# A change to a kernel

A Trainium2 kernel in Tile for eight cores. Each change is traced through the code before it is run; then its result is given, and at the end why.

## The inputs

From the reference program:

~~~python
D_MODEL = 2048
BATCH = 1
SEQ = 256
DEPTH = 1
EPS = 1e-6
D_MIX = D_MODEL
D_CONV = D_MIX // 4
CONV_WIDTH = 31
D_GLA = D_MIX // 2
GLA_HEADS = 4
GLA_DK = D_GLA // 2 // GLA_HEADS
GLA_DV = D_GLA // GLA_HEADS
GLA_KEY = GLA_HEADS * GLA_DK
GLA_RANK = 16
GLA_GATE_NORMALIZER = 16.0
GLA_CHUNK = 64
D_FOX = D_MIX - D_CONV - D_GLA
FOX_HEADS = 4
FOX_DH = D_FOX // FOX_HEADS
FOX_BLOCK = 128
IN_SPLITS = (D_CONV, D_CONV, GLA_KEY, GLA_KEY, D_GLA, D_GLA, GLA_RANK, D_FOX, D_FOX, D_FOX, FOX_HEADS)
D_IN = 2 * D_CONV + 2 * GLA_KEY + 2 * D_GLA + GLA_RANK + 3 * D_FOX + FOX_HEADS
N_GROUPS = 4
EXPERTS_PER_GROUP = 8
D_EXPERT = D_MODEL // 4
TOP_K_INNER = 2
kernel_name = 'hymba_style_conv_gla_fox_hmoe'
_drawn_inputs = setup_float32
def setup_float32(seed: int = 0) -> dict:
    key = jax.random.key(0)
    ks = jax.random.split(key, 24)
    f32 = jnp.float32
    nrm = lambda k, shape, s: jax.random.normal(k, shape, f32) * s
    L = DEPTH
    return {
        'x': nrm(ks[0], (BATCH, SEQ, D_MODEL), 1.0),
        'norm1_g': 1.0 + nrm(ks[1], (L, D_MODEL), 0.02),
        'w_in': nrm(ks[2], (L, D_MODEL, D_IN), D_MODEL ** -0.5),
        'conv_w': nrm(ks[3], (L, CONV_WIDTH, D_CONV), CONV_WIDTH ** -0.5),
        'conv_b': nrm(ks[4], (L, D_CONV), 0.01),
        'conv_ln_g': 1.0 + nrm(ks[5], (L, D_CONV), 0.02),
        'conv_ln_b': nrm(ks[6], (L, D_CONV), 0.01),
        'gla_w2': nrm(ks[7], (L, GLA_RANK, GLA_KEY), GLA_RANK ** -0.5),
        'gla_b2': nrm(ks[8], (L, GLA_KEY), 0.01),
        'gla_norm_g': 1.0 + nrm(ks[9], (L, GLA_DV), 0.02),
        'fox_f_b': 2.0 + nrm(ks[10], (L, FOX_HEADS), 0.5),
        'w_out': nrm(ks[11], (L, D_MIX, D_MODEL), D_MIX ** -0.5),
        'norm2_g': 1.0 + nrm(ks[12], (L, D_MODEL), 0.02),
        'router_group_w': nrm(ks[13], (L, D_MODEL, N_GROUPS), D_MODEL ** -0.5),
        'router_group_b': nrm(ks[14], (L, N_GROUPS), 0.01),
        'router_expert_w': nrm(ks[15], (L, N_GROUPS, D_MODEL, EXPERTS_PER_GROUP), D_MODEL ** -0.5),
        'router_expert_b': nrm(ks[16], (L, N_GROUPS, EXPERTS_PER_GROUP), 0.01),
        'ffn_w_gate': nrm(ks[17], (L, N_GROUPS, EXPERTS_PER_GROUP, D_MODEL, D_EXPERT), D_MODEL ** -0.5),
        'ffn_w_up': nrm(ks[18], (L, N_GROUPS, EXPERTS_PER_GROUP, D_MODEL, D_EXPERT), D_MODEL ** -0.5),
        'ffn_w_down': nrm(ks[19], (L, N_GROUPS, EXPERTS_PER_GROUP, D_EXPERT, D_MODEL), D_EXPERT ** -0.5),
        'final_norm_g': 1.0 + nrm(ks[20], (D_MODEL,), 0.02),
    }
def setup_float32(seed=0):
    import zlib
    import numpy as np
    out = dict(_drawn_inputs(seed))
    spreads = {}
    factors = {'conv_b': 5.547,
     'conv_ln_g': 17.144,
     'conv_ln_b': 34.989,
     'gla_b2': 24.744,
     'gla_norm_g': 13.041,
     'router_group_b': 14.442,
     'router_expert_b': 14.041,
     'final_norm_g': 8.21,
     'fox_f_b': 3.196,
     'norm2_g': 4.461}
    for name, (base, spread) in spreads.items():
        noise = np.random.default_rng([zlib.crc32(name.encode()), seed]).standard_normal(out[name].shape)
        drawn = base * np.exp(spread * noise) if base else spread * noise
        out[name] = __import__('jax').numpy.asarray(drawn.astype(out[name].dtype))
    for name, factor in factors.items():
        out[name] = (out[name] * factor).astype(out[name].dtype)
    return out
def setup_inputs():
    return {k: jnp.asarray(v).astype(jnp.bfloat16) for k, v in setup_float32(0).items()}
~~~

## The kernel

This version passes the check below. Parts that the changes do not touch are left out, as marked.

~~~python
from contextlib import ExitStack
from concourse import mybir
import concourse.bass as bass
F32 = mybir.dt.float32
F16 = mybir.dt.float16
BF = mybir.dt.bfloat16
I32 = mybir.dt.int32
ALU = mybir.AluOpType
ACTF = mybir.ActivationFunctionType
AX = mybir.AxisListType
ET = mybir.EngineType
EPS = 1e-6
GROUPS = [list(range(8))]
ALL8 = ("core_a", "core_b", "hbm")
BIG = 1e30
CAP = 64
NW, NL = 6, 3
OUTSTANDING = 4
def input_shard_spec():
    ex = (None, ("core_a", "core_b"), "hbm", None, None)
    return {"w_out": (None, ALL8, None), "ffn_w_gate": ex, "ffn_w_up": ex, "ffn_w_down": ex}
def kernel(tc, ins, outs):
    nc = tc.nc
    V, A, G, PE, SP = nc.vector, nc.scalar, nc.gpsimd, nc.tensor, nc.sync
    out = outs[0]
    pid = nc.partition_id()
    role = (pid // 2 + 1) // 2
    def ts2(eng, o, i, s1, s2, op0, op1):
        return eng.tensor_scalar(out=o, in0=i, scalar1=s1, scalar2=s2, op0=op0, op1=op1)
    with ExitStack() as st, nc.allow_low_precision(reason="0/1 sums and fp16 values"):
        cst = st.enter_context(tc.sbuf_pool(name="cst", bufs=1))
        wts = st.enter_context(tc.sbuf_pool(name="wts", bufs=NW))
        mid = st.enter_context(tc.sbuf_pool(name="mid", bufs=1))
        psp = st.enter_context(tc.psum_pool(name="psp", bufs=8))
        def bank(dt=F32):
            return psp.tile([128, 512 if dt == F32 else 1024], dt, name="bk", tag="bk")
        compute = {e: role for e in (ET.PE, ET.Activation, ET.DVE, ET.Pool)}
        tc.switch_hint(compute, 3, "role")
        mhalf = cst.tile([128, 2], F32, name="mhalf")
        G.memset(mhalf[:], -0.5)
        def dep(a, b, cls):
            a, b = (getattr(x, "ins", x) for x in (a, b))
            tc.add_manual_dep(a, b.name, mybir.DependencyInfo(cls, mybir.DependencyReason.DATA), reason="order")
        def order_after(a, b):
            dep(a, b, mybir.DependencyClass.NoSync)
        def rsq(o):
            return G.tensor_tensor(out=o, in0=o, in1=mhalf[0:o.shape[0], 0:o.shape[1]], op=ALU.pow)
        early = tc.sbuf_pool(name="early", bufs=1)
        ep = early.__enter__()
        xt = ep.tile([128, 2, 2048], BF, name="xt")
        for i in range(2):
            (A if i else SP).dma_start(out=xt[:, i, :], in_=ins["x"][0, i * 128:(i + 1) * 128, :])
        pa = cst.tile([20, 128], BF, name="pa")
        SP.dma_start(out=pa[0:16, :], in_=ins["norm1_g"][0].rearrange("(k p) -> k p", p=128))
        cwa = ep.tile([31, 512], BF, name="cwa")
        w2a = ep.tile([16, 512], BF, name="w2a")
        pb = cst.tile([30, 128], BF, name="pb")
        fb = cst.tile([1, 4], BF, name="fb")
        def row_params(names, r0):
            for name, n in names:
                SP.dma_start(out=pb[r0:r0 + n, :], in_=ins[name][0].rearrange("(k p) -> k p", p=128))
                r0 += n
        w0 = ep.tile([128, 16, 256], BF, name="w0")
        w1 = ep.tile([128, 16, 256], BF, name="w1")
        w2 = ep.tile([128, 16, 256], BF, name="w2")
        w3 = ep.tile([128, 16, 16], BF, name="w3")
        win = ins["w_in"][0]
        def snap(v, hi):
            return SP.snap(nc.s_assert_within(v, 0, hi, skip_runtime_bounds_check_because="a function of the core index, in range for all 8"))
        def wl(dst, off):
            n = dst.shape[2]
            SP.dma_start(out=dst, in_=win[:, bass.ds(snap(off, 5652 - n), n)].rearrange("(k p) c -> p k c", p=128))
        me = SP.partition_id()
        ph, h2 = snap(me % 2, 1), snap(me // 2, 3)
        rr = snap((h2 + 1) // 2, 2)
# ... lines 76 to 79 left out
        wl(w0[:, :, 128:256], oq + 128 + 384 * gla)
        SP.dma_start(out=cwa[:], in_=ins["conv_w"][0])
        SP.dma_start(out=pa[16:20, :], in_=ins["gla_b2"][0].rearrange("(k p) -> k p", p=128))
        SP.dma_start(out=w2a[:], in_=ins["gla_w2"][0])
        wl(w0[:, :, 0:128], oq)
        row_params((("conv_b", 4), ("conv_ln_g", 4), ("conv_ln_b", 4), ("gla_norm_g", 2)), 0)
        SP.dma_start(out=fb[:], in_=ins["fox_f_b"][:, :])
        b5 = snap(512 + 256 * me, 4096)
        wl(w1[:], b5 + 1024 * rr + 528 * fox)
        row_params((("norm2_g", 16),), 14)
        wl(w2[:], b5 + 2048 * rr - 1008 * fox)
        wo = mid.tile([128, 2, 2048], BF, name="wo", tag="m8", bufs=3)
        SP.dma_start(out=wo[:], in_=ins["w_out"][0].rearrange("(k p) c -> p k c", p=128))
        wrg = cst.tile([128, 4, 16], BF, name="wrg")
        wre = cst.tile([128, 4, 4, 32], BF, name="wre")
        rbb = cst.tile([32, 36], BF, name="rbb")
        g2r = cst.tile([128, 4, 4], BF, name="g2r")
        fgb = cst.tile([128, 512], BF, name="fgb")
# ... lines 98 to 105 left out
        def sdma(o, i):
            d = SP.dma_start(out=o, in_=i)
            if len(hist) >= OUTSTANDING:
                dep(d, hist[-OUTSTANDING], mybir.DependencyClass.Sync)
            hist.append(d)
            if small and len(hist) > 2:
                o, i = small.pop(0)
                SP.dma_start(out=o, in_=i)
        def load_w(t, idx):
            if idx < 8:
                src, c0, width = (wg_d, wu_d)[idx // 4], 0, 512
            else:
                src, c0, width = wd_d, 512 * (idx - 8), 512 if idx < 11 else 256
            step = 1024 // width
            for c in range(0, 512, width):
                for kk in range(4):
                    r0 = 128 * kk + (512 * (idx % 4) if idx < 8 else 0)
                    for e in range(0, 4, step):
                        sdma(t[:, 4 * kk + e:4 * kk + e + step, c:c + width], src[e:e + step, r0:r0 + 128, c0 + c:c0 + c + width].rearrange("e p c -> p e c"))
        W = []
        for idx in range(NW):
            t = wts.tile([128, 16, 512], BF, name="wt", tag="wt")
            load_w(t, idx)
            W.append(t)
        ones = cst.tile([128, 128], F32, name="ones")
        V.memset(ones[:], 1.0)
        mean_w = cst.tile([128, 1], F32, name="mean_w")
        V.memset(mean_w[:], 1.0 / 512)
        idf = cst.tile([128, 128], F32, name="idf")
        G.affine_select(out=idf[:], in_=ones[:], pattern=[[-1, 128]], compare_op=ALU.is_equal, fill=0.0, base=0, channel_multiplier=1)
        idh = cst.tile([128, 128], F16, name="idh")
        V.tensor_copy(idh[:], idf[:])
        idb = cst.tile([128, 128], BF, name="idb")
        V.tensor_copy(idb[:], idf[:])
        pidv = nc.vector.partition_id()
        selx = cst.tile([128, 2, 32], BF, name="selx")
# ... lines 142 to 144 left out
        sel = cst.tile([128, 2, 32], F16, name="sel")
# ... lines 146 to 148 left out
        tj = cst.tile([128, 32], F32, name="tj")
        V.tensor_reduce(out=tj[:], in_=idf[:].rearrange("p (j t) -> p t j", j=4), axis=AX.X, op=ALU.add)
        zt = cst.tile([128, 512], BF, name="zt")
        G.memset(zt[:], 0.0)
        last_pe = [None]
        def keep_warm(n):
            b = bank()
            for _ in range(n):
                d = PE.matmul(b[:], zt[:, 0:128], zt[:], start=True, stop=True)
                if last_pe[0] is not None:
                    order_after(d, last_pe[0])
                last_pe[0] = d
        own = cst.tile([128, 1], F32, name="own")
        V.tensor_reduce(out=own[:], in_=selx[:, 0, :], axis=AX.X, op=ALU.add)
        hT = ep.tile([128, 16, 256], F16, name="hT")
        sq = hT[:].rearrange("p k t -> p (k t)").rearrange("p (i d) -> p i d", i=2)
        ss = cst.tile([128, 2, 2], F32, name="ss")
        rs1 = cst.tile([128, 2], F32, name="rs1")
        dgx = cst.tile([128, 2, 128], F16, name="dgx")
        paf = cst.tile([128, 20], F32, name="paf")
# ... lines 169 to 171 left out
        for i in range(2):
# ... lines 173 to 181 left out
            for k in range(16):
                PE.matmul(bks[k // 2][:, 256 * (k % 2) + 128 * i:256 * (k % 2) + 128 * i + 128], xt[:, i, 128 * k:128 * k + 128], dgx[:, i, :], start=True, stop=True)
        for b in range(8):
            v = bks[b][:].rearrange("p (k t) -> p k t", k=2)
            if b % 2 == 0:
                V.tensor_tensor(out=hT[:, 2 * b:2 * b + 2, :], in0=v, in1=g1f[:, 2 * b:2 * b + 2].unsqueeze(2).to_broadcast([128, 2, 256]), op=ALU.mult)
            else:
                for kk in range(2):
                    A.mul(hT[:, 2 * b + kk, :], v[:, kk, :], g1f[:, 2 * b + kk:2 * b + kk + 1])
        xo = cst.tile([128, 512], BF, name="xo")
        bx = bank()
        for i in range(2):
            for j in range(4):
                PE.matmul(bx[32 * j:32 * j + 32, :], selx[:, i, :], xt[:, i, 512 * j:512 * j + 512], start=(i == 0), stop=(i == 1), tile_position=(0, 32 * j))
        A.copy(xo[:], bx[:])
        pcf = cst.tile([128, 8], F32, name="pcf")
        pbf = cst.tile([128, 30], F32, name="pbf")
        g2f = pbf[:, 14:30]
        def late_params():
            bt = bank(BF)
            PE.transpose(bt[:, 0:30], pb[:], idb[0:30, 0:30])
            V.tensor_copy(pbf[:], bt[:, 0:30])
        ut = cst.tile([128, 128], F32, name="ut")
        G.affine_select(out=ut[:], in_=ones[:], pattern=[[1, 128]], compare_op=ALU.is_gt, fill=0.0, base=0, channel_multiplier=-1)
        iot = cst.tile([128, 2, 4, 32], F16, name="iot")
        G.iota(iot[:], pattern=[[32, 2], [0, 4], [1, 32]], base=0, channel_multiplier=0, allow_small_or_imprecise_dtypes=True)
        rsc = cst.tile([128, 2], F32, name="rsc")
        stt = mid.tile([128, 4], F32, name="stt")
        G.memset(stt[:], 0.0)
        mix = mid.tile([128, 2, 256], F16, name="mix")
        stall = mid.tile([128, 8, 4], F32, name="stall")
        yc = ep.tile([128, 2, 256], F32, name="yc")
        def proj_cm(dst, w, c0, n):
            for k in range(16):
                PE.matmul(dst, w[:, k, c0:c0 + n], hT[:, k, :], start=(k == 0), stop=(k == 15))
        def proj_tm(dst, w):
            for i in range(2):
                for k in range(16):
                    PE.matmul(dst[:, 256 * i:256 * i + 256], hT[:, k, 128 * i:128 * i + 128], w[:, k, :], start=(k == 0), stop=(k == 15))
        def conv_arm():
            with tc.sbuf_pool(name="c1", bufs=1) as c1:
                cwr = c1.tile([31, 256], BF, name="cwr")
                V.tensor_copy(cwr[:], cwa[:, bass.ds((pidv % 2) * 256, 256)])
                cwT = c1.tile([128, 2, 31], BF, name="cwT")
                bt = bank(BF)
                for c in range(2):
                    PE.transpose(bt[:, 32 * c:32 * c + 31], cwr[:, 128 * c:128 * c + 128], idb[0:31, 0:31])
                V.tensor_scalar(out=cwT[:], in0=bt[:, 0:64].rearrange("p (c w) -> p c w", c=2)[:, :, 0:31], scalar1=0.5, scalar2=None, op0=ALU.mult)
                dg = c1.tile([128, 2, 31, 128], BF, name="dg")
                for c in range(2):
                    (V if c == 0 else G).tensor_tensor(out=dg[:, c], in0=idb[:].unsqueeze(1).to_broadcast([128, 31, 128]),
                                                       in1=cwT[:, c].unsqueeze(2).to_broadcast([128, 31, 128]), op=ALU.mult)
                th = c1.tile([128, 2, 256], F32, name="th")
                up = c1.tile([128, 2, 286], F16, name="up")
# ... lines 236 to 247 left out
                ysq = c1.tile([128, 2, 256], F32, name="ysq")
                st0 = c1.tile([128, 4], F32, name="st0")
                bs = [None, None]
                def stats(c):
                    bs[c] = bank()
                    for i in range(2):
                        for s_, src in enumerate((yc, ysq)):
                            last_pe[0] = PE.matmul(bs[c][:, 2 * i + s_:2 * i + s_ + 1], src[:, c, 128 * i:128 * i + 128], mean_w[:], start=True, stop=True)
                for c in range(2):
                    by = bank()
                    for w in range(31):
                        PE.matmul(by[:, 0:256], dg[:, c, w, :], up[:, c, w:w + 256], start=(w == 0), stop=(w == 30))
                        if c == 1 and w == 15:
                            stats(0)
                            V.tensor_copy(st0[:], bs[0][:, 0:4])
# ... lines 263 to 267 left out
        def conv_end():
            with tc.sbuf_pool(name="c2", bufs=1) as c2:
                pch = c2.tile([128, 4], F32, name="pch")
                V.tensor_scalar(out=pch[:], in0=pcf[:, 2:6], scalar1=0.5, scalar2=None, op0=ALU.mult)
                s4 = c2.tile([128, 2, 2], F32, name="s4")
                V.tensor_reduce(out=s4[:].rearrange("p i s -> p (i s)"), in_=stall[:].rearrange("p r f -> p f r"), axis=AX.X, op=ALU.add)
                bb = bank()
                for i in range(2):
                    PE.matmul(bb[:, 128 * i:128 * i + 128], s4[:, i, 0:1].to_broadcast([128, 128]), idf[:], start=True, stop=True)
                keep_warm(2)
                m2 = c2.tile([128, 2], F32, name="m2")
# ... lines 279 to 285 left out
                for i in range(2):
                    PE.matmul(br[:, 128 * i:128 * i + 128], m2[:, i:i + 1].to_broadcast([128, 128]), idf[:], start=True, stop=True)
                keep_warm(8)
                ysg = c2.tile([128, 2, 256], F32, name="ysg")
# ... lines 290 to 296 left out
        def gla_arm():
            with tc.sbuf_pool(name="gl", bufs=1) as gl:
                msk = gl.tile([128, 2, 64], F32, name="msk")
                G.memset(msk[:], 0.0)
                G.affine_select(out=msk[0:64, 0, :], in_=ones[0:64, 0:64], pattern=[[1, 64]], compare_op=ALU.is_ge, fill=0.0, base=0, channel_multiplier=-1)
                G.affine_select(out=msk[64:128, 1, :], in_=ones[64:128, 0:64], pattern=[[1, 64]], compare_op=ALU.is_ge, fill=0.0, base=0, channel_multiplier=-1)
                rst = gl.tile([128, 4, 64], F32, name="rst")
                G.memset(rst[:], 1.0)
# ... lines 305 to 307 left out
                alt = gl.tile([16, 256], F16, name="alt")
# ... lines 309 to 311 left out
                w2g = gl.tile([16, 128], BF, name="w2g")
                V.tensor_copy(w2g[:], w2a[:, bass.ds((pidv + 2) % 4 * 128, 128)])
                V.tensor_copy(pcf[:, 0:1], paf[:, bass.ds(16 + (pidv + 2) % 4, 1)])
                PE.matmul(bz[:, 0:256], w2g[:], alt[:], start=True, stop=True)
                proj_cm(bqk[:, 256:512], w0, 128, 128)
                za = gl.tile([128, 256], F32, name="za")
                zm = gl.tile([128, 256], F32, name="zm")
# ... lines 319 to 323 left out
                cum = gl.tile([128, 4, 64], F32, name="cum")
                V.tensor_tensor_scan(cum[:].rearrange("p n c -> p (n c)"), rst[:].rearrange("p n c -> p (n c)"), zm[:], 0.0, ALU.mult, ALU.add)
                ec = gl.tile([128, 4, 64], F32, name="ec")
                ei = gl.tile([128, 4, 64], F32, name="ei")
                ke = gl.tile([128, 4, 64], F32, name="ke")
# ... lines 329 to 333 left out
                qd = gl.tile([128, 256], F32, name="qd")
                ki = gl.tile([128, 256], F32, name="ki")
                ked = gl.tile([128, 256], F16, name="ked")
# ... lines 337 to 343 left out
                vt = gl.tile([128, 2, 256], F16, name="vt")
# ... lines 345 to 348 left out
                ket = gl.tile([128, 2, 128], F16, name="ket")
                A.copy(ket[:], bk[:, 0:256].rearrange("p (i c) -> p i c", i=2))
                bat = bank()
                for i in range(2):
                    PE.matmul(bat[:, 128 * i:128 * i + 128], ki[:, 128 * i:128 * i + 128], qd[:, 128 * i:128 * i + 128], start=True, stop=True)
                att = gl.tile([128, 2, 128], F16, name="att")
                V.tensor_tensor(out=att[:], in0=bat[:, 0:256].rearrange("p (i c) -> p i c", i=2),
# ... lines 356 to 358 left out
                S = [None]
                for n in range(3):
                    bkv = bank()
                    r = 64 * (n % 2)
                    PE.matmul(bkv[:, 0:256], ket[r:r + 64, n // 2, :], vt[r:r + 64, n // 2, :], start=True, stop=True)
                    s = gl.tile([128, 256], F32, name=f"s{n}")
                    if n == 0:
                        V.tensor_copy(s[:], bkv[:, 0:256])
                    else:
                        V.scalar_tensor_tensor(out=s[:], in0=S[n][:], scalar=ec[:, n, 63:64], in1=bkv[:, 0:256], op0=ALU.mult, op1=ALU.add)
                    S.append(s)
                th = gl.tile([128, 2, 256], F32, name="th")
                gs = gl.tile([128, 2, 256], F32, name="gs")
# ... lines 372 to 375 left out
                osq = gl.tile([128, 2, 256], F32, name="osq")
                bo = [bank(), bank()]
                bss = bank()
                for c in range(2):
                    for i in range(2):
                        o0 = 128 * i
                        PE.matmul(bo[c][:, o0:o0 + 128], vt[:, i, 128 * c:128 * c + 128], att[:, i, :], start=True, stop=True)
                        for b in range(2):
                            n = 2 * i + b
                            if n == 0:
                                continue
                            PE.matmul(bo[c][:, o0 + 64 * b:o0 + 64 * b + 64], S[n][:, 128 * c:128 * c + 128], qd[:, 64 * n:64 * n + 64],
                                      start=False, stop=True, skip_group_check=True)
                    V.scalar_tensor_tensor(out=mix[:, c], in0=gs[:, c], scalar=pbf[:, 12 + c:13 + c], in1=bo[c][:, 0:256], op0=ALU.mult, op1=ALU.mult)
                    A.activation(osq[:, c], bo[c][:, 0:256], ACTF.Square, scale=1.0 / 16)
# ... lines 391 to 395 left out
        def fox_arm():
            with tc.sbuf_pool(name="fx", bufs=1) as fx:
                one2 = fx.tile([2, 256], F32, name="one2")
                G.memset(one2[:], 1.0)
                one1 = fx.tile([1, 256], F16, name="one1")
                G.memset(one1[:], 1.0)
                hsel = fx.tile([2, 2, 128], F32, name="hsel")
                V.tensor_copy(hsel[:], idf[0:2, 0:2].unsqueeze(2).to_broadcast([2, 2, 128]))
                mneg = fx.tile([128, 128], BF, name="mneg")
                G.memset(mneg[:], 0.0)
                G.affine_select(out=mneg[:], in_=mneg[:], pattern=[[-1, 128]], compare_op=ALU.is_ge, fill=-BIG, base=0, channel_multiplier=1)
                bq, bkk, bvv = bank(), bank(), bank()
                for c in (1, 0):
                    proj_cm(bq[:, 256 * c:256 * c + 256], w0, 128 * c, 128)
                fb2 = fx.tile([1, 2], BF, name="fb2")
# ... lines 411 to 415 left out
                fa = fx.tile([2, 256], F32, name="fa")
                fm = fx.tile([2, 256], F32, name="fm")
# ... lines 418 to 422 left out
                nF = fx.tile([2, 256], F32, name="nF")
                V.tensor_tensor_scan(nF[:], one2[:], fm[:], 0.0, ALU.mult, ALU.add)
                qT = fx.tile([128, 2, 256], F16, name="qT")
# ... lines 426 to 428 left out
                kT = fx.tile([128, 2, 256], F16, name="kT")
# ... lines 430 to 443 left out
                for i in range(2):
                    n = 128 * (i + 1)
                    for h in range(2):
                        mx = fx.tile([128, 1], F32, name=f"mx{h}{i}")
                        V.tensor_reduce(out=mx[:], in_=scs[h, i], axis=AX.X, op=ALU.max, negate=True)
                        pe_ = fx.tile([128, 256], F32, name=f"pe{h}{i}")
                        sm = fx.tile([128, 1], F32, name=f"sm{h}{i}")
                        A.activation(pe_[:, 0:n], scs[h, i], ACTF.Exp, bias=mx[:], accum_out=sm[:])
                        V.reciprocal(sm[:], sm[:])
                        p_ = fx.tile([128, 256], F16, name=f"ph{h}{i}")
                        V.tensor_scalar(out=p_[:, 0:n], in0=pe_[:, 0:n], scalar1=sm[:], scalar2=None, op0=ALU.mult)
                        phs[h, i] = p_
                vt = fx.tile([128, 2, 256], F16, name="vt")
# ... lines 457 to 465 left out
                pT = fx.tile([128, 6, 128], F16, name="pT")
# ... lines 467 to 474 left out
        wr = cst.tile([128, 16, 36], F32, name="wr")
        def router_weights(after):
            g2q = g2r[:].rearrange("p j c -> p (j c)")
            srcs = [(0, 4, wrg[:])] + [(4 + 8 * g, 8, wre[:, g]) for g in range(4)]
            for c, n, src in srcs:
                d = G.tensor_tensor(out=wr[:, :, c:c + n], in0=src.rearrange("p j (c e) -> p (j c) e", c=4), in1=g2q.unsqueeze(2).to_broadcast([128, 16, n]), op=ALU.mult)
                dep(d, after, mybir.DependencyClass.Sync)
        part = mid.tile([128, 4, 2, 512], F16, name="part", tag="m8", bufs=3)
        recv = mid.tile([128, 4, 2, 512], F16, name="recv", tag="m8", bufs=3)
        with tc.collective(replica_groups=GROUPS, shared_outs=[stall[:], recv[:]], sems=3, stream="st") as cc:
            def stats_exchange():
                inc = cc.remote_dma_broadcast_einops(stall[:], stt[:], remote_sem=cc.sems[0], repeat="R p f -> S p R f")
                cc.wait_inc(cc.sems[0], inc, acquire=[stall[:]])
            def project_out(scaled):
                for half in range(2):
                    for j in (2 * half, 2 * half + 1):
                        for i in range(2):
                            b = bank()
                            for kt in range(2):
                                PE.matmul(b[:], mix[:, kt, 128 * i:128 * i + 128], wo[:, kt, 512 * j:512 * j + 512], start=(kt == 0), stop=(kt == 1))
                            if i == 0 and scaled:
                                last_v = V.tensor_scalar(out=part[:, j, i, :], in0=b[:], scalar1=rsc[:, 0:1], scalar2=None, op0=ALU.mult)
                            elif i == 0:
                                last_v = V.tensor_copy(part[:, j, i, :], b[:])
                            elif scaled:
                                A.mul(part[:, j, i, :], b[:], rsc[:, 1:2])
                            else:
                                A.copy(part[:, j, i, :], b[:])
                    fl = lambda t: t[:, 2 * half:2 * half + 2].rearrange("p j i f -> p (j i f)")
                    inc = cc.remote_dma_broadcast_einops(fl(recv), fl(part), remote_sem=cc.sems[1 + half], rearrange="R (S a) x -> S (R a) x", sizes=dict(a=16))
                    cc.wait_inc(cc.sems[1 + half], inc, acquire=[recv[:, 2 * half:2 * half + 2]])
                router_weights(last_v)
            for r in tc.Switch(compute, 3, hint="role"):
                if r == 0:
                    conv_arm()
                    stats_exchange()
                    conv_end()
                else:
                    stats_exchange()
                    (gla_arm if r == 1 else fox_arm)()
                project_out(r == 1)
        early.__exit__(None, None, None)
        def alltoall(dst, src, stream):
            with tc.collective(replica_groups=GROUPS, shared_outs=[dst], sems=1, stream=stream) as cc:
                inc = cc.remote_dma_broadcast_einops(dst, src, remote_sem=cc.sems[0], rearrange="R (S a) x -> S (R a) x", sizes=dict(a=16))
                cc.wait_inc(cc.sems[0], inc, acquire=[dst])
        def allgather(dst, src, stream):
            with tc.collective(replica_groups=GROUPS, shared_outs=[dst], sems=1, stream=stream) as cc:
                inc = cc.remote_dma_broadcast_einops(dst, src, remote_sem=cc.sems[0], repeat="R (i a) d -> S (R a) i d", sizes=dict(a=16))
                cc.wait_inc(cc.sems[0], inc, acquire=[dst])
        keep_warm(16)
        late = st.enter_context(tc.sbuf_pool(name="late", bufs=1, reuse_waits="tile"))
        for idx in range(NW, NW + NL):
            t = late.tile([128, 16, 512], BF, name=f"wl{idx}")
            load_w(t, idx)
            W.append(t)
        x1f = late.tile([128, 512], F32, name="x1f")
        x1h = late.tile([128, 512], F16, name="x1h")
        xT = late.tile([128, 4, 128], F32, name="xT")
        scr = xT[:].rearrange("p c t -> p (c t)")
        ssj = late.tile([128, 1], F32, name="ssj")
        b = bank()
        for j in range(4):
            PE.matmul(b[32 * j:32 * j + 32, :], idb[:, 32 * j:32 * j + 32], xo[:], start=True, stop=False, tile_position=(0, 32 * j))
        for half in range(2):
            for i in range(2):
                for j in (2 * half, 2 * half + 1):
                    PE.matmul(b[32 * j:32 * j + 32, :], sel[:, i, :], recv[:, j, i, :], start=False, stop=(i == 1), tile_position=(0, 32 * j))
        keep_warm(5)
        V.tensor_copy(x1f[:], b[:])
        A.copy(x1h[:], b[:])
        A.activation(scr, b[:], ACTF.Square, scale=2048 ** -0.5, accum_out=ssj[:])
        rx = mid.tile([128, 8, 512], F16, name="rx", tag="m8", bufs=3)
        def gather_rows(dst, src, stream):
            with tc.collective(replica_groups=GROUPS, shared_outs=[dst], sems=1, stream=stream) as cc:
                inc = cc.remote_dma_broadcast_einops(dst, src, remote_sem=cc.sems[0], repeat="R (q a) f -> S (R a) q f", sizes=dict(a=16))
                cc.wait_inc(cc.sems[0], inc, acquire=[dst])
        gather_rows(rx[:], x1h[:], "ag")
        NM = 40
        meta = late.tile([32, NM], F32, name="meta")
        G.memset(meta[:], 0.0)
        for h in range(2):
            bt = bank()
            for c in range(2):
                PE.transpose(bt[:, 128 * c:128 * c + 128], x1f[:, 2 * h + c::4], idf[:])
            (A.copy if h else V.tensor_copy)(xT[:, 2 * h:2 * h + 2], bt[:, 0:256].rearrange("p (k t) -> p k t", k=2))
        bl = bank()
        PE.matmul(bl[0:32, 36:37], tj[:], ssj[:], start=True, stop=True)
        rstd = meta[:, 36:37]
        ts2(V, rstd, bl[0:32, 36:37], EPS, None, ALU.add, ALU.bypass)
# ... lines 565 to 569 left out
        lj = late.tile([128, 36], F32, name="lj")
        V.tensor_copy(lj[:], bl[:, 0:36])
        bl = bank()
        PE.matmul(bl[0:32, 0:36], tj[:], lj[:], start=True, stop=True)
        keep_warm(26)
        lg = late.tile([32, 36], F32, name="lg")
        V.scalar_tensor_tensor(out=lg[:], in0=bl[0:32, 0:36], scalar=rstd, in1=rbb[:], op0=ALU.mult, op1=ALU.add)
        sm = late.tile([32, 16], F32, name="smr")
        V.tensor_reduce(out=sm[:, 0:1], in_=lg[:, 0:4], axis=AX.X, op=ALU.max)
        gp = late.tile([32, 4], F32, name="gp")
        ts2(V, gp[:], lg[:, 0:4], sm[:, 0:1], -BIG, ALU.is_lt, ALU.mult)
        ge = late.tile([32, 4], F32, name="ge")
        ts2(V, sm[:, 5:6], sm[:, 0:1], -1.0, None, ALU.mult, ALU.bypass)
        A.activation(ge[:], lg[:, 0:4], ACTF.Exp, bias=sm[:, 5:6], accum_out=sm[:, 1:2])
        el = late.tile([32, 4, 8], F32, name="el")
        V.tensor_tensor(out=el[:], in0=lg[:, 4:36].rearrange("p (g e) -> p g e", g=4), in1=gp[:].unsqueeze(2).to_broadcast([32, 4, 8]), op=ALU.add)
        elf = el[:].rearrange("p g e -> p (g e)")
        t8 = late.tile([32, 8], F32, name="t8")
        V.max(t8[:], elf)
        ts2(V, sm[:, 2:3], t8[:, 0:1], -1.0, None, ALU.mult, ALU.bypass)
        ee = late.tile([32, 32], F32, name="ee")
# ... lines 591 to 596 left out
        rm = late.tile([128, 2, NM], F32, name="rm")
        allgather(rm[:], meta[:], "agm")
        cw = late.tile([128, 2, 4], F32, name="cw")
        mk = late.tile([128, 2, 4], F32, name="mk")
        V.tensor_scalar(out=mk[:], in0=rm[:, :, bass.ds(pidv * 4, 4)], scalar1=0.0, scalar2=None, op0=ALU.is_gt)
        bp = bank()
        PE.matmul(bp[:, 0:8], ut[:], mk[:].rearrange("p i e -> p (i e)"), start=True, stop=True)
        PE.matmul(bp[:, 4:8], ones[:], mk[:, 0, :], start=False, stop=True, skip_group_check=True)
        V.tensor_copy(cw[:], rm[:, :, bass.ds(pidv * 4, 4)])
        bc = bank()
        PE.matmul(bc[0:1, 0:8], ones[:, 0:1], mk[:].rearrange("p i e -> p (i e)"), start=True, stop=True)
        pos = late.tile([128, 2, 4], F32, name="pos")
        ts2(V, pos[:], mk[:], -1024.0, 1024.0, ALU.mult, ALU.add)
        V.tensor_tensor(out=pos[:], in0=pos[:], in1=bp[:, 0:8].rearrange("p (i e) -> p i e", i=2), op=ALU.add)
        oh = late.tile([128, 2, 2, 4, 32], F16, name="oh")
        ohr = late.tile([128, 2, 256], F16, name="ohr")
        for i in range(2):
            V.tensor_tensor(out=oh[:, i], in0=iot[:], in1=pos[:, i, :].unsqueeze(1).unsqueeze(3).to_broadcast([128, 2, 4, 32]), op=ALU.is_equal)
            V.tensor_scalar(out=ohr[:, i, :], in0=oh[:, i].rearrange("p a e s -> p (a e s)"), scalar1=rm[:, i, 36:37], scalar2=None, op0=ALU.mult)
        xg = part[:].rearrange("p j i f -> p (j i f)").rearrange("p (k n) -> p k n", k=16)
        for q in range(8):
# ... lines 618 to 622 left out
            if q % 2 == 0:
                V.tensor_tensor(out=xg[:, 2 * q:2 * q + 2, :], in0=b[:].rearrange("p (k n) -> p k n", k=2),
                                in1=g2f[:, 2 * q:2 * q + 2].unsqueeze(2).to_broadcast([128, 2, 256]), op=ALU.mult)
            else:
                for kk in range(2):
                    A.mul(xg[:, 2 * q + kk, :], b[:, 256 * kk:256 * kk + 256], g2f[:, 2 * q + kk:2 * q + kk + 1])
        cmx = late.tile([1, 6], F32, name="cmx")
        cov = late.tile([1, 1], I32, name="cov")
        V.tensor_reduce(out=cmx[:, 0:4], in_=bc[0:1, 0:8].rearrange("p (i e) -> p e i", i=2), axis=AX.X, op=ALU.add)
        V.tensor_reduce(out=cmx[:, 4:5], in_=cmx[:, 0:4], axis=AX.X, op=ALU.max)
        V.tensor_scalar(out=cov[:], in0=cmx[:, 4:5], scalar1=float(CAP), scalar2=None, op0=ALU.is_gt)
        ov_engines = (ET.PE, ET.Activation, ET.DVE, ET.Pool, ET.SP)
        over = nc.values_load(cov[0:1, 0:1], engines=list(ov_engines), min_val=0, max_val=1)
        for i in range(2):
            V.tensor_tensor(out=oh[:, i], in0=oh[:, i], in1=cw[:, i, :].unsqueeze(1).unsqueeze(3).to_broadcast([128, 2, 4, 32]), op=ALU.mult)
        ohT = late.tile([128, 2, 2, 128], F16, name="ohT")
# ... lines 639 to 648 left out
        for idx in range(NW + NL, 12):
            t = wts.tile([128, 16, 512], BF, name="wt", tag="wt")
            load_w(t, idx)
            W.append(t)
        bt = bank(F16)
        for p in range(2):
            for i in range(2):
                PE.transpose(bt[:, 256 * p + 128 * i:256 * p + 128 * i + 128], oh[:, i, p].rearrange("t e s -> t (e s)"), idh[:])
        V.tensor_copy(ohT[:].rearrange("q p i t -> q (p i t)"), bt[:, 0:512])
        hT = late.tile([128, 2, 4, 128], F16, name="hTe")
        bt = bank(F16)
        for p in range(2):
            sg = tmp.tile([128, 512], F32, name="sg", tag="sg")
            A.activation(sg[:], bg[p][:], ACTF.Silu)
            h = tmp.tile([128, 512], F16, name="hh", tag="hh")
            V.tensor_tensor(out=h[:], in0=sg[:], in1=bu[p][:], op=ALU.mult)
            for fc in range(4):
                PE.transpose(bt[:, 512 * p + 128 * fc:512 * p + 128 * fc + 128], h[:, 128 * fc:128 * fc + 128], idh[:])
            keep_warm(4 if p == 0 else 2)
            (A.copy if p else V.tensor_copy)(hT[:, p].rearrange("f c s -> f (c s)"), bt[:, 512 * p:512 * p + 512])
        def overflow():
            with tc.sbuf_pool(name="ovp", bufs=1) as op:
                xa = recv[:].rearrange("p j i f -> p (j i f)").rearrange("p (k t) -> p k t", k=16)
                ha = part[:].rearrange("p j i f -> p (j i f)").rearrange("p (m t) -> p m t", m=16)
                dg = op.tile([128, 2, 128], F16, name="dg")
                cwo = op.tile([128, 2, 4], F16, name="cwo")
                mo = op.tile([128, 2, 4], F32, name="mo")
                V.tensor_scalar(out=mo[:], in0=pos[:], scalar1=float(CAP), scalar2=None, op0=ALU.is_ge)
                V.tensor_tensor(out=cwo[:], in0=mo[:], in1=cw[:], op=ALU.mult)
                for i in range(2):
                    V.tensor_scalar(out=dg[:, i, :], in0=idh[:], scalar1=rm[:, i, 36:37], scalar2=None, op0=ALU.mult)
                for k in range(16):
                    b = bank()
                    for i in range(2):
                        PE.matmul(b[:, 128 * i:128 * i + 128], rx[:, 2 * (k // 4) + i, 128 * (k % 4):128 * (k % 4) + 128], dg[:, i, :], start=True, stop=True)
                    V.tensor_scalar(out=xa[:, k, :], in0=b[:, 0:256], scalar1=g2f[:, k:k + 1], scalar2=None, op0=ALU.mult)
                for e in range(4):
                    bcw = bank()
                    for i in range(2):
                        PE.matmul(bcw[:, 128 * i:128 * i + 128], cwo[:, i, e:e + 1].to_broadcast([128, 128]), idh[:], start=True, stop=True)
                    cb = op.tile([128, 256], F32, name="cb", tag="cb")
                    V.tensor_copy(cb[:], bcw[:, 0:256])
                    acc = []
                    for src in (wg_d, wu_d):
                        bb = [bank() for _ in range(2)]
                        for half in range(2):
                            for fc in range(2):
                                for kq in range(4):
                                    wp = tmp.tile([128, 4, 128], BF, name="wp", tag="hh")
                                    f0 = 256 * half + 128 * fc
                                    G.dma_start(out=wp[:], in_=src[e].rearrange("(k p) c -> p k c", p=128)[:, 4 * kq:4 * kq + 4, f0:f0 + 128])
                                    for kk in range(4):
                                        k = 4 * kq + kk
                                        PE.matmul(bb[half][:, 256 * fc:256 * fc + 256], wp[:, kk, :], xa[:, k, :], start=(k == 0), stop=(k == 15))
                        acc.append(bb)
                    for half in range(2):
                        so = tmp.tile([128, 2, 256], F32, name="so", tag="sg")
                        A.activation(so[:], acc[0][half][:].rearrange("p (c t) -> p c t", c=2), ACTF.Silu)
                        V.tensor_tensor(out=so[:], in0=so[:], in1=cb[:].unsqueeze(1).to_broadcast([128, 2, 256]), op=ALU.mult)
                        V.tensor_tensor(out=ha[:, 4 * e + 2 * half:4 * e + 2 * half + 2, :], in0=so[:], in1=acc[1][half][:].rearrange("p (c t) -> p c t", c=2), op=ALU.mult)
                for j in range(4):
                    bb = [bank() for _ in range(2)]
                    for m in range(16):
                        wp = tmp.tile([128, 512], BF, name="wq", tag="hh")
                        G.dma_start(out=wp[:], in_=wd_d[m // 4][128 * (m % 4):128 * (m % 4) + 128, 512 * j:512 * j + 512])
                        for i in range(2):
                            PE.matmul(bb[i][:], ha[:, m, 128 * i:128 * i + 128], wp[:], start=(m == 0), stop=(m == 15))
                    for i in range(2):
                        r = rx[:, 2 * j + i, :]
                        V.scalar_tensor_tensor(out=r, in0=r, scalar=own[:], in1=bb[i][:], op0=ALU.mult, op1=ALU.add)
        zall = wts.tile([128, 8, 512], F16, name="zall", tag="wt")
        rf = late.tile([32, 2], F32, name="rf")
        rfa = late.tile([128, 2, 1], F32, name="rfa")
        late_w = late.tile([1, 1], BF, name="late_w")
        ss2 = late.tile([128, 2], F32, name="ss2")
        G.memset(ss2[:], 0.0)
        junk = late.tile([128, 2, 1], F32, name="junk")
        ccs = []
        def send(dst, src, n, **pattern):
            cc = ccs[0]
            inc = cc.remote_dma_broadcast_einops(dst, src, remote_sem=cc.sems[n], sizes=dict(a=16), **pattern)
            cc.wait_inc(cc.sems[n], inc, acquire=[dst])
        chunks = [(0, 0, 512), (1, 0, 512), (2, 0, 512), (3, 0, 256), (3, 256, 256)]
        def gather_chunk(js, n):
            send(zall[:, 2 * js[0]:2 * js[-1] + 2, :], x1h[32 * js[0]:32 * js[-1] + 32, :], n, repeat="R (q a) d -> S (R a) q d")
        def reduce_chunk(js, c0, w):
            bz = bank()
            r, c = slice(32 * js[0], 32 * js[-1] + 32), slice(c0, c0 + w)
            for i in range(2):
                for j in js:
                    PE.matmul(bz[32 * j:32 * j + 32, 0:w], sel[:, i, :], recv[:, j, i, c], start=(i == 0), stop=(i == 1), tile_position=(0, 32 * j))
            ops = [lambda: A.activation(scr[r, c], bz[r, 0:w], ACTF.Square, scale=2048 ** -0.5, accum_out=ss2[r, c0 // 256:c0 // 256 + 1]),
                   lambda: V.tensor_tensor(out=x1h[r, c], in0=bz[r, 0:w], in1=fgb[r, c], op=ALU.mult)]
            for op in ops[::-1] if js[0] == 0 else ops:
                op()
        def finish():
            send(junk[:], ss2[0:32, 0:1], 8, repeat="R (i a) d -> S (R a) i d")
            for n, (j, c0, w) in enumerate(chunks):
                c = slice(c0, c0 + w)
                last = n == len(chunks) - 1
                by = [bank(), bank()]
                for fc in range(4):
                    for p in range(2):
                        for e in range(4):
                            PE.matmul(by[p][32 * e:32 * e + 32, 0:w], hT[:, p, fc, 32 * e:32 * e + 32], W[8 + j][:, 4 * fc + e, c],
                                      start=(fc == 0), stop=(fc == 3), tile_position=(0, 32 * e))
                ys = []
                for p in range(2):
                    y = tmp.tile([128, 512], F16, name="ysb", tag=f"ysb{p}")
                    (V.tensor_copy if p and last else A.copy)(y[:, 0:w], by[p][:, 0:w])
                    ys.append(y)
                for i in range(2):
                    b = bank()
                    r = rx[:, 2 * j + i, c]
                    on_act = last and i == 1
                    if on_act:
                        PE.matmul(b[:, 0:w], idh[:], r, start=True, stop=False)
                    for p in range(2):
                        PE.matmul(b[:, 0:w], ohT[:, p, i, :], ys[p][:, 0:w], start=(p == 0 and not on_act), stop=(p == 1))
                    if on_act:
                        A.copy(part[:, j, i, c], b[:, 0:w])
                    else:
                        V.tensor_tensor(out=part[:, j, i, c], in0=b[:, 0:w], in1=r, op=ALU.add)
                if n == 0:
                    G.tensor_copy(late_w[:], W[11][0:1, 7, 256:257])
                if n == 1:
                    flat = lambda t: t[:, 0:2].rearrange("p j i f -> p (j i f)")
                    send(flat(recv), flat(part), 0, rearrange="R (S a) x -> S (R a) x")
                elif n > 1:
                    send(recv[:, j, :, c], part[:, j, :, c], n - 1, rearrange="R (S a) i f -> S (R a) i f")
            for js in ((0, 1), (2,)):
                reduce_chunk(js, 0, 512)
                gather_chunk(js, 4 + js[0] // 2)
            reduce_chunk((3,), 0, 256)
            reduce_chunk((3,), 256, 256)
            bl = bank()
            for n in range(2):
                PE.matmul(bl[0:32, 0:1], tj[:], ss2[:, n:n + 1], start=(n == 0), stop=(n == 1))
            ts2(V, rf[:, 0:1], bl[0:32, 0:1], EPS, None, ALU.add, ALU.bypass)
            send(rfa[:], rf[:, 0:1], 6, repeat="R (i a) d -> S (R a) i d")
            gather_chunk((3,), 7)
            rsq(rfa[:, :, 0])
            fo = part[:].bitcast(BF)
            for i in range(2):
                for h in range(2):
                    src, dst = zall[:, 4 * h + i:4 * h + 4:2, :], fo[:, 2 * h:2 * h + 2, i]
                    if i and h:
                        A.mul(dst, src, rfa[:, i])
                    else:
                        V.tensor_scalar(out=dst, in0=src, scalar1=rfa[:, i], scalar2=None, op0=ALU.mult)
                    (A if h else SP).dma_start(out=out[0, 128 * i:128 * i + 128, 1024 * h:1024 * h + 1024].rearrange("p (j f) -> p j f", j=2), in_=dst)
        with tc.collective(replica_groups=GROUPS, shared_outs=[recv[:], zall[:], rfa[:], junk[:]], sems=9, stream="fin") as cc:
            ccs.append(cc)
            for r in tc.Switch({e: over for e in ov_engines}, 2):
                if r == 0:
                    V.tensor_scalar(out=rx[:], in0=rx[:], scalar1=own[:], scalar2=None, op0=ALU.mult)
                else:
                    overflow()
                finish()
~~~

## The check

Each version is built for the chip and then run in the instruction-level simulator with its race detector on. The run must end, and the outputs must be finite and agree with the reference within bounds. A version can fail by a data race, a semaphore race, a deadlock, NaN or inf, wrong values, a read of memory that it has not written, or a refusal by the build. The simulator fills memory that was never written with NaN and refuses most reads of bytes that still belong to an earlier tile. Tile gives a tile its slot at its first write; tiles of one tag take their slots in the order in which the code first writes them, while other ready work may be reordered; a deadlock over slots is found when the kernel is built. The race detector takes semaphore waits and drains, with what follows from them, as order. Queue order serves between TensorE's matmuls and transposes, except in the row-tile case below; on another engine it does not order a compute instruction's write after an earlier compute instruction's read, whatever the distance. It also counts as data races, when nothing orders them, two engines on one PSUM bank and 32-partition quadrant, reads included; two matmuls from different row tiles of one tiling mode into one bank and quadrant; and two Pool instructions in which different Q7 cores both read or both write the same 16 partitions, the cores being counted from each operand's start partition. A wait on an engine's compute instruction covers its earlier compute instructions. Most reads of SBUF or PSUM bytes last written under another tensor's name are refused, padding included.

## Change 1, to the kernel above

~~~diff
--- before.py
+++ after.py
@@ -13,7 +13,7 @@
 GROUPS = [list(range(8))]
 ALL8 = ("core_a", "core_b", "hbm")
 BIG = 1e30
-CAP = 64
+CAP = 32
 NW, NL = 6, 3
 OUTSTANDING = 4
 def input_shard_spec():
@@ -204,7 +204,7 @@
         ut = cst.tile([128, 128], F32, name="ut")
         G.affine_select(out=ut[:], in_=ones[:], pattern=[[1, 128]], compare_op=ALU.is_gt, fill=0.0, base=0, channel_multiplier=-1)
         iot = cst.tile([128, 2, 4, 32], F16, name="iot")
-        G.iota(iot[:], pattern=[[32, 2], [0, 4], [1, 32]], base=0, channel_multiplier=0, allow_small_or_imprecise_dtypes=True)
+        G.iota(iot[:], pattern=[[2000, 2], [0, 4], [1, 32]], base=0, channel_multiplier=0, allow_small_or_imprecise_dtypes=True)
         rsc = cst.tile([128, 2], F32, name="rsc")
         stt = mid.tile([128, 4], F32, name="stt")
         G.memset(stt[:], 0.0)
~~~

### Trace

1. Hunks.
 - `CAP = 32`: alters `scalar1=float(CAP)` in the `cov` test (`is_gt`) and in `mo` (`is_ge`, inside `overflow()`). No shape or tag uses it in the printed lines.
 - `pattern=[[2000, 2], [0, 4], [1, 32]]`: alters the values of `iot` [128, 2, 4, 32] in fp16. Same tile and engine, same bytes written.

2. Values of `iot`. p=0 gives 0..31 and p=1 gives 2000..2031. Are these exact in fp16? Integers up to 2048 are, so 2031 is safe.

3. What can match? `pos` is `mk * -1024 + 1024` plus the strict prefix from `ut` (`is_gt`). The `ones` matmul adds the first half's total to columns 4:8. A selected token holds rank 0..255. An unselected one holds 1024 plus at most 256, so 1280. Does 1280 reach 2000? No: p=1 of `oh` is all zeros for every token, and p=0 holds ranks 0..31 only.

4. Does an empty p=1 half bring NaN? `ohr` is zero there times finite `rm`. The lines that gather into `xg` (618 to 622) and the gate/up matmuls (639 to 648) are partly left out. The printed tail multiplies `Silu` of `bg[1]` by `bu[1]`; zero inputs give zero. `ohT[:, 1]` is zero, so p=1 adds nothing to `part`.

5. Is every rank covered once? With count 32, the last rank is 31, caught by p=0; `cov` is 32 > 32 = 0 and no overflow is needed. With count 33, rank 32 is missed by p=0, `cov` is 1, and `mo` is 32 >= 32 = 1. With count 50, ranks 32..49 go to `overflow()`. Unselected tokens have `mo` = 1, but their `cw` is zero. The two constants partition the ranks exactly.

6. Is the overflow arm now taken? The mean is 256 * 2 / 32 = 16 per expert. `conv_ln_g` is scaled by about 17 and may give tokens a common part that skews routing, so a count above 32 on some core is likely. The arm must then be right.

7. Arithmetic of `overflow()`. `xa` is `recv` seen as 16 x 256 = 4096 elements, its full size. For k=0 the lhsT is `rx[:, 0 + i, 0:128]`, for k=7 `rx[:, 2 + i, 384:512]`, for k=15 `rx[:, 6 + i, 384:512]`; `dg` carries rstd, `g2f[:, k:k+1]` the gain. `cb` broadcasts the weight of token t over all partitions. For e=0 `ha` rows 0..3, for e=3 rows 12..15; the down loop reads `wd_d[m // 4]` rows `128 * (m % 4)`, the same order. `rx` then becomes `rx * own + bb`, matching the other arm's `rx * own`.

8. PSUM. `bb[half]` holds fc=0 then fc=1 in one bank; the second group's start clears bits, not data, by the Trainium skill's PSUM page, and the first group has ended. Live banks: 4 for `acc` and one `bcw`, within 8. A reads `acc[0]` and V reads `acc[1]`, different banks.

9. Weights. `wp` and `wq` are bf16 from bf16, so no cast, issued from `G`. Each refill of tag `hh` is a tile whose release follows the matmul that reads it. `ha` overlays `part` under its own name, so earlier reads of `xg` are tracked.

10. Can a peer without overflow write `recv` while this core still uses `xa`? `recv` is in `shared_outs` of the `fin` collective, opened before the Switch. A peer's first write is the n == 1 send. Before it, `finish()` issues `send(junk[:], ss2[0:32, 0:1], 8, ...)`, whose `cc.wait_inc` needs the increments of all eight cores, the overflowing one included. That core's `finish()` stands after `overflow()`. The source `ss2` was set by `G.memset(ss2[:], 0.0)` long before, so data alone does not hold this send; its place in the arm's order does. The printed code does not show which engine issues it, so a residual doubt stays.

11. Different arms on different cores: both run the same `finish()` with the same nine semaphores, so counts agree; slower cores only delay the rest.

12. Forecast. No wrong value, unwritten read or illegal operand follows from the change. The riskiest access is `xa` in `recv` on an overflowing core, closed by the all-core `junk` exchange ahead of any `recv` send. If that exchange were hoisted, a data race would come first. A pass is expected.

Verdict before the run: it passes the check (chance of passing: 73 in 100).

### Result

The version failed with a data race.

~~~text
concourse.bass_interp.WorkerRaceCondition: Worker process crashed during simulation: 3 (exit code 1), 4 (exit code 1), 8 (exit code 1)
Worker 3 raised bass_rust.RaceCondition: Multi-core race on recv_419: prior op issued by core 2, current op issued by core 4 (detected on core 2)
WRITE(recv_419) without proper synchronization with prior op READ(recv_419) which is core 2 PE instruction #2245, but this WRITE is only synchronized with core 2 PE instructions through #879.
Prior Instruction I-2978 :  PE Matmult out=[dt.float32@bk_2903_set+256:[[512, 128], [1, 256]]] in=[dt.float16@recv_419_set:[[4096, 128], [1, 256]], dt.bfloat16@wp_2976_set:[[512, 128], [1, 128]]] start_tensor_calc=True stop_tensor_calc=False tile_size=(128, 128) tile_position=(0, 0) ldweights=False  layer=timed_kernel
Current Instruction I-1908 :  PL RemoteDMABroadcastHostgenTriggerAnt wait:S[DVE_88]>=142 out=[dt.float16@recv_419_set:[[4096, 128], [1, 2048]]] in=[dt.float16@part_418_set:[[4096, 128], [1, 2048]]] contiguous_bytes=4096 remote_sem=106 remote_sem_name=collective_5_88 local_sem_update=SyncUpdate(sync_type='semaphore', id=124, ant_name='DMAHOSTGEN2_88', update_mode='sem-add-imm', update_value=16, update_reg=None) src_stride_d=4194304 src_stride_i=262144 src_stride_j=0 dst_stride_s=4194304 dst_stride_i=262144 dst_stride_j=0 dim_i=16 dim_j=1 dst_shared=False cce=0 cce_dtype=0 replica_group_size=8 p [cut]
Prior Instruction Traceback:
File "kernel.py", line 806, in kernel
overflow()
File "kernel.py", line 702, in overflow
PE.matmul(bb[half][:, 256 * fc:256 * fc + 256], wp[:, kk, :], xa[:, k, :], start=(k == 0), stop=(k == 15))
Current Instruction Traceback:
File "kernel.py", line 807, in kernel
finish()
~~~

## Trying a fix

Core 2's prior read, I-2978 (PE #2245), is the gate/up matmul of `overflow()` on `xa`, a view of `recv`. Core 4's current write, I-1908, covers 2048 elements of `recv`: the `n == 1` send of `flat(recv)`. It knows core 2's PE only through #879. Step 10 took `junk` for a barrier, but its `cc.wait_inc` executes nothing and acquires only `junk`, which nobody reads; its source `ss2` does not depend on `overflow()` either. `CAP = 32` sends core 2 into that arm while core 4 proceeds. A repair must keep overflow scratch out of every `shared_outs` buffer. `W[6]`, up weights by `load_w`, is private and likely finished with; half of each of its 16 rows holds 16 x 256 fp16. A blocking `junk` wait alone would not order the peers' signals after `xa`. `ha` in `part` is local, so it may stay.

~~~diff
--- before.py
+++ after.py
@@ -669,5 +669,5 @@
         def overflow():
             with tc.sbuf_pool(name="ovp", bufs=1) as op:
-                xa = recv[:].rearrange("p j i f -> p (j i f)").rearrange("p (k t) -> p k t", k=16)
+                xa = W[6][:].bitcast(F16)[:, :, 0:256]
                 ha = part[:].rearrange("p j i f -> p (j i f)").rearrange("p (m t) -> p m t", m=16)
                 dg = op.tile([128, 2, 128], F16, name="dg")
~~~

`overflow()` no longer touches `recv`, so no peer's send can meet its reads. `W[6]` keeps its own name and is no remote destination, and Tile orders the new writes after the earlier matmuls on it. No space is added: 256 of 512 two-byte columns are used in each of 16 rows. The bitcast mirrors `part[:].bitcast(BF)`. What remains is a fault later in the overflow arm that this race hid, or a left-out later use of `W[6]`; both seem unlikely. Chance of passing: 82 in 100.

The patched version passed the check.

The pass confirms that, once `recv` is out of `overflow()`, this race is gone and no hidden fault shows; it was not run on a chip. The patch cures the fault, adds no cross-core order and keeps the change whole. The forecast's "a left-out later use of `W[6]`" cannot exist: every line after 648 is printed, and `finish()` reads only `W[8 + j]` and `W[11]`. A tile from `ovp` would be another place, if space allows. The sentence "A repair must keep overflow scratch out of every `shared_outs` buffer" is too strict: a `junk` send whose source is written only after the last read of `xa`, together with `block_collective=True` on its wait, would also put every peer's push after those reads.

## Why change 1 failed

The rule that decides the case is settled from the tools' source: a default `cc.wait_inc` executes nothing; it holds back this core's later accesses to its `acquire=` buffers, and here not the push into `recv`. A buffer in `shared_outs` of an open collective is therefore open to peers' pushes during the arm, unless something else orders those pushes after it. With `CAP = 64` the same alias stood in the code; likely no core overflowed, so the arm did not run and nothing else protected it.

A chip would be exposed too: nothing printed makes the fast core wait for the slow core's arm, and a push that lands early replaces `xa` rows before later matmuls read them. The Trainium skill's architecture page calls unsynced concurrent access to the same memory a real hazard.

The trace in hindsight. Step 10 went wrong. It asked the right question, then closed it with "whose `cc.wait_inc` needs the increments of all eight cores", assuming without checking that the declared count stops the issuing core. `send` ends in `cc.wait_inc(cc.sems[n], inc, acquire=[dst])`, with `junk[:]` as `dst`. The exchange uses slot 8 and the first push into `recv` slot 0, and nothing printed makes that push wait for the exchange's count.

The step's remaining doubt, which engine issues the send, was beside the point: the message shows Pool for the push into `recv`, yet the order is still missing. Its words "its place in the arm's order does" were unsupported as well, since Tile may reorder ready work. Step 12 repeats the false closing line, and step 11's "slower cores only delay the rest" fails with it, since fast cores do not stop.

Step 6 rightly expected the arm to be taken, and the message shows core 2 in it. The rank arithmetic of steps 3 and 5 recounts correctly, and the patched version's pass agrees with it.

To carry over. When a change makes a rarely taken arm run inside an open collective, check each buffer the arm reuses against `shared_outs`, and do not credit a default `cc.wait_inc` with holding back a later push that touches none of its `acquire=` buffers.
